# A change to a kernel

A Trainium2 kernel in Tile for eight cores. Each change is traced through the code before it is run; then its result is given, and at the end why.

## The inputs

From the reference program:

~~~python
D_MODEL = 1024
BATCH = 1
SEQ = 512
DEPTH = 2
GRID_W = 64
CTX_LEN = 256
HEAD_DIM = 128
N_Q_HEADS = 4
N_KV_HEADS = 2
ATTN_WIDTH = N_Q_HEADS * HEAD_DIM
KV_WIDTH = N_KV_HEADS * HEAD_DIM
CONV_WIDTH = D_MODEL - ATTN_WIDTH
SHORT_CONV_K = 3
IN_PROJ_WIDTH = ATTN_WIDTH + 2 * KV_WIDTH + 3 * CONV_WIDTH
PROJ_SPLITS = (ATTN_WIDTH,
               ATTN_WIDTH + KV_WIDTH,
               ATTN_WIDTH + 2 * KV_WIDTH,
               ATTN_WIDTH + 2 * KV_WIDTH + CONV_WIDTH,
               ATTN_WIDTH + 2 * KV_WIDTH + 2 * CONV_WIDTH)
Q_BLOCK = 128
ROPE_THETA = 10000.0
POOL_WINDOWS = (2, 4, 8, 16)
N_POOL_GROUPS = len(POOL_WINDOWS)
POOL_GROUP = D_MODEL // N_POOL_GROUPS
D_FF = 2816
FFN_CONV_K = 3
N_MOD = 6
EPS = 1e-6
N_EVEN = (DEPTH + 1) // 2
N_ODD = DEPTH // 2
kernel_name = "hybrid_gqa_shortconv_pool_convglu_dit"
_drawn_inputs = setup_float32
def setup_float32(seed: int = 0) -> dict:
    key = jax.random.key(0)
    ks = jax.random.split(key, 24)
    f32 = jnp.float32
    nrm = lambda k, shape, s: jax.random.normal(k, shape, f32) * s
    d = D_MODEL
    return {
        "x": nrm(ks[0], (BATCH, SEQ, d), 1.0),
        "c": nrm(ks[1], (BATCH, d), 1.0),
        "ctx": nrm(ks[2], (BATCH, CTX_LEN, d), 1.0),
        "c_ctx": nrm(ks[3], (d,), 1.0),
        "ada_w": nrm(ks[4], (DEPTH, d, N_MOD * d), 0.5 * d ** -0.5),
        "ada_b": nrm(ks[5], (DEPTH, N_MOD * d), 0.02),
        "mix_norm": 1.0 + nrm(ks[6], (DEPTH, d), 0.02),
        "ffn_norm": 1.0 + nrm(ks[7], (DEPTH, d), 0.02),
        "even_w_in": nrm(ks[8], (N_EVEN, d, IN_PROJ_WIDTH), d ** -0.5),
        "even_q_gain": 1.0 + nrm(ks[9], (N_EVEN, HEAD_DIM), 0.02),
        "even_k_gain": 1.0 + nrm(ks[10], (N_EVEN, HEAD_DIM), 0.02),
        "even_conv_w": nrm(ks[11], (N_EVEN, SHORT_CONV_K, CONV_WIDTH), SHORT_CONV_K ** -0.5),
        "even_w_out": nrm(ks[12], (N_EVEN, ATTN_WIDTH + CONV_WIDTH, d), (ATTN_WIDTH + CONV_WIDTH) ** -0.5),
        "odd_pool_w": nrm(ks[13], (N_ODD, N_POOL_GROUPS, POOL_GROUP, POOL_GROUP), POOL_GROUP ** -0.5),
        "odd_pool_scale": 1.0 + nrm(ks[14], (N_ODD, d), 0.02),
        "ffn_w_up": nrm(ks[15], (DEPTH, d, 2 * D_FF), d ** -0.5),
        "ffn_conv_w": nrm(ks[16], (DEPTH, FFN_CONV_K, D_FF), FFN_CONV_K ** -0.5),
        "ffn_conv_b": nrm(ks[17], (DEPTH, D_FF), 0.02),
        "ffn_w_down": nrm(ks[18], (DEPTH, D_FF, d), D_FF ** -0.5),
    }
def setup_float32(seed=0):
    import zlib
    import numpy as np
    out = dict(_drawn_inputs(seed))
    spreads = {}
    factors = {'ctx': 7.528,
     'c_ctx': 2.768,
     'mix_norm': 5.342,
     'ffn_norm': 34.449,
     'even_q_gain': 64.0,
     'even_k_gain': 64.0,
     'odd_pool_scale': 64.0,
     'ffn_conv_b': 50.305}
    for name, (base, spread) in spreads.items():
        noise = np.random.default_rng([zlib.crc32(name.encode()), seed]).standard_normal(out[name].shape)
        drawn = base * np.exp(spread * noise) if base else spread * noise
        out[name] = __import__('jax').numpy.asarray(drawn.astype(out[name].dtype))
    for name, factor in factors.items():
        out[name] = (out[name] * factor).astype(out[name].dtype)
    return out
def setup_inputs():
    return {k: jnp.asarray(v).astype(jnp.bfloat16) for k, v in setup_float32(0).items()}
~~~

## The kernel

This version passes the check below.

~~~python
import numpy as np
import ml_dtypes
from concourse import bass, mybir
BF = mybir.dt.bfloat16
F32 = mybir.dt.float32
AL = mybir.AluOpType
AF = mybir.ActivationFunctionType
AX = mybir.AxisListType
RG = [list(range(8))]
EPS = 1e-6
CH = (128, 128, 96)
MESH = ("core_a", "core_b", "hbm")
def input_shard_spec():
    return {
        "c": (None, MESH),
        "c_ctx": (MESH,),
        "ada_w": (None, MESH, None),
        "ffn_w_down": (None, MESH, None),
    }
def _tables():
    inv = 10000.0 ** (-np.arange(0, 64, 2, dtype=np.float64) / 64)
    def rope(tok):
        out = np.zeros((len(tok), 2, 128))
        for i, t in enumerate(tok):
            if t is None:
                out[i, 0] = 1.0
                continue
            for a, pos in enumerate((t // 64, t % 64)):
                ang = pos * inv
                out[i, 0, a * 64:a * 64 + 32] = out[i, 0, a * 64 + 32:a * 64 + 64] = np.cos(ang)
                out[i, 1, a * 64:a * 64 + 32] = -np.sin(ang)
                out[i, 1, a * 64 + 32:a * 64 + 64] = np.sin(ang)
        return out
    tabs = np.zeros((8, 128, 512 + 256 + 256 + 2))
    for r in range(8):
        j = r // 4
        for a in range(2):
            tabs[r, :, a * 256:(a + 1) * 256] = rope([256 * j + 128 * a + p for p in range(128)]).reshape(128, 256)
        tabs[r, :, 512:768] = rope([64 * r + i - 32 if 32 <= i < 96 else None for i in range(128)]).reshape(128, 256)
        for g, w in enumerate((2, 4, 8, 16)):
            for m in range(64):
                t = 64 * r + m
                lo, hi = max(t - w // 2, 0), min(t + w - w // 2, 512)
                for k in range(lo, hi):
                    tabs[r, k - 64 * r + 8, 768 + g * 64 + m] += 1.0 / (hi - lo)
                tabs[r, m + 8, 768 + g * 64 + m] -= 1.0
        tabs[r, :, 1024] = 1.0 if j == 0 else 0.0
        tabs[r, :, 1025] = 1.0 if j == 1 else 0.0
    return tabs.astype(ml_dtypes.bfloat16)
def _body(tc, ins, out, st, bank, tab_d, id_d):
    nc = tc.nc
    V, S, G, T = nc.vector, nc.scalar, nc.gpsimd, nc.tensor
    D = nc.sync.dma_start
    SYNC = mybir.DependencyInfo(mybir.DependencyClass.Sync, mybir.DependencyReason.DATA)
    def gate(dma, on):
        tc.add_manual_dep(dma.ins, on.ins.name, SYNC, reason="paced load")
    def Dg(on, out, in_):
        d = D(out=out, in_=in_)
        if on is not None:
            gate(d, on)
        return d
    x = ins["x"]
    cT = st([128, 2], "cT")
    D(out=cT[:, 0:1], in_=ins["c"].rearrange("o p -> p o"))
    S.dma_start(out=cT[:, 1:2], in_=ins["c_ctx"].rearrange("(p o) -> p o", o=1))
    ident = st([128, 128], "ident")
    S.dma_start(out=ident[:], in_=id_d[:, :])
    S.preload_act_table_set("natural_log_exp_and_others")
    adaA = st([128, 2048], "adaA")
    D(out=adaA[:], in_=ins["ada_w"][0, :, 0:2048])
    pid = nc.sync.partition_id()
    jj = pid // 4
    qq = pid % 4
    gpid = G.partition_id()
    xs = st([97, 1024], "xs")
    G.dma_start(out=xs[32:96, :], in_=x[0, bass.ds(gpid * 64, 64), :])
    G.dma_start(out=xs[0:32, :], in_=ins["ctx"][0, bass.ds(gpid * 32, 32), :])
    D(out=xs[96:97, :], in_=x[0, bass.ds(256 - jj, 1), :])
    xo = st([128, 2, 1024], "xo")
    w_in = ins["even_w_in"][0].rearrange("(b p) n -> p b n", p=128)
    w_kv = [st([128, 8, 256], f"w_kv{i}", tag=f"wk{i}") for i in range(2)]
    D(out=w_kv[0][:, 4:8, :], in_=w_in[:, 4:8, 512:768])
    vecs = st([128, 128], "vecs")
    D(out=vecs[0:96, :], in_=ins["ada_b"].rearrange("l (b c) -> (l b) c", c=128))
    D(out=vecs[96:112, :], in_=ins["mix_norm"].rearrange("l (b c) -> (l b) c", c=128))
    D(out=vecs[112:128, :], in_=ins["ffn_norm"].rearrange("l (b c) -> (l b) c", c=128))
    gains = st([128, 2, 128], "gains")
    D(out=gains[:, 1, :], in_=ins["even_k_gain"][0:1, :].to_broadcast([128, 128]))
    D(out=gains[:, 0, :], in_=ins["even_q_gain"][0:1, :].to_broadcast([128, 128]))
    eps = st([128, 1], "eps", F32)
    V.memset(eps[:], EPS)
    mhalf = st([128, 1], "mhalf", F32)
    V.memset(mhalf[:], -0.5)
    ones = st([128, 128], "ones")
    V.memset(ones[:], 1.0)
    vec2 = st([35, 128], "vec2")
    G.memset(vec2[:], 0.0)
    wz = st([128, 512], "wz")
    V.memset(wz[:], 0.0)
    def warm(n, w=512):
        ps = bank()
        for _ in range(n):
            T.matmul(ps[:, 0:w], lhsT=ones[:], rhs=wz[:, 0:w], start=True, stop=True)
    cf = st([128, 2], "cf", F32)
    V.tensor_scalar(cf[:], cT[:], -1.0, 80.0, AL.mult, AL.min)
    S.activation(cf[:], cf[:], AF.Exp)
    V.tensor_scalar(cf[:], cf[:], 1.0, None, AL.add)
    V.reciprocal(cf[:], cf[:])
    cp = st([128, 2], "cp", F32)
    sc = st([128, 2, 2], "sc")
    V.tensor_tensor(sc[:, :, 0], cf[:], cT[:], AL.mult)
    V.tensor_tensor(cp[:], cf[:], cT[:], AL.mult)
    V.tensor_tensor(sc[:, :, 1], cp[:], sc[:, :, 0], AL.subtract)
    def mods_mm(ada, nblk, nw, name, now=True):
        ps = bank()
        w = 2 * nw
        for b in range(nblk):
            T.matmul(ps[:, b * w:(b + 1) * w], lhsT=ada[:, b * 128:(b + 1) * 128],
                     rhs=sc[:, 0:nw, :].rearrange("p w h -> p (w h)"), start=True, stop=True)
        n = nblk * nw
        mine = st([128, n], name + "m", F32)
        def red():
            return V.tensor_reduce(mine[:], ps[:, 0:2 * n].rearrange("p (c h) -> p c h", h=2), AX.X, AL.add)
        return mine, red() if now else red
    def flagged(name):
        f = st([1, 1], "flag" + name, F32)
        return G.memset(f[:], 0.0)
    flags = {}
    class Exchange:
        def __init__(self, outs, sems, stream):
            self.cm = tc.collective(replica_groups=RG, shared_outs=[t[:] for t in outs], sems=sems, stream=stream)
            self.cc = self.cm.__enter__()
            self.k = 0
            self.todo = []
        def send(self, dst, dst_ap, src_ap, **kw):
            sem = self.cc.sems[self.k]
            self.k += 1
            self.todo.append((sem, self.cc.remote_dma_broadcast_einops(dst_ap, src_ap, remote_sem=sem, **kw), dst))
        def done(self, name=None):
            if name:
                flags[name] = flagged(name)
            for sem, inc, dst in self.todo:
                self.cc.wait_inc(sem, inc, acquire=[dst[:]])
            self.todo = []
        def close(self):
            self.cm.__exit__(None, None, None)
    GATHER = dict(repeat="R p f -> S p R f")
    A2A = dict(rearrange="R p S f -> S p R f")
    def mods_x(ex, every, mine, n, name):
        ex.send(every, every[:], mine[:], **GATHER)
        ex.done(name)
        return st([128, n], name + "r", F32)
    def mods_red(every, red):
        V.tensor_reduce(red[:], every[:].rearrange("p r c -> p c r"), AX.X, AL.add)
    FAP = ((0, 1), (1, 2), (2, 4), (4, 6), (6, 8))
    kT = st([128, 8, 96], "kT")
    vA = st([96, 8, 128], "vA")
    rC = st([128, 8, 80], "rC")
    rA = st([128, 8, 80], "rA")
    mAe, mBe, m2e, mCe = [st([128, 8, n], f"m{i}e", F32) for i, n in (("A", 32), ("B", 8), ("2", 16), ("C", 24))]
    def new_fa(l):
        return [st([128, 8, b - a, 64], f"fa{l}{p}", tag=f"fa{p}") for p, (a, b) in enumerate(FAP)]
    fa0 = new_fa(0)
    exA = Exchange([mAe, kT, vA, rC, rA, mBe, m2e, mCe] + fa0, 13, "A")
    warm(8)
    mAm, gA = mods_mm(adaA, 16, 2, "mA")
    mA = mods_x(exA, mAe, mAm, 32, "mA")
    G.dma_start(out=vec2[8:11, :], in_=ins["even_conv_w"][0, :, bass.ds((gpid % 4) * 128, 128)])
    G.dma_start(out=vec2[0:8, :], in_=ins["odd_pool_scale"].rearrange("l (b c) -> (l b) c", c=128))
    fcw = ins["ffn_conv_w"].rearrange("l t n -> (l t) n")
    def load_fc(c):
        G.dma_start(out=vec2[11 + 6 * c:17 + 6 * c, 0:CH[c]], in_=fcw[:, bass.ds(gpid * 352 + 128 * c, CH[c])])
        G.dma_start(out=vec2[29 + 2 * c:31 + 2 * c, 0:CH[c]], in_=ins["ffn_conv_b"][:, bass.ds(gpid * 352 + 128 * c, CH[c])])
    load_fc(0)
    load_fc(1)
    Dg(gA, w_kv[0][:, 0:4, :], w_in[:, 0:4, 512:768])
    D(out=xo[:, 0, :], in_=x[0, bass.ds(jj * 256, 128), :])
    tabs = st([128, 768], "tabs")
    tabk = st([128, 256], "tabk")
    tab_r = tab_d[bass.ds(pid, 1)].rearrange("o p f -> p (o f)")
    D(out=tabk[:], in_=tab_r[:, 512:768])
    D(out=xo[:, 1, :], in_=x[0, bass.ds(jj * 256 + 128, 128), :])
    D(out=tabs[:, 0:512], in_=tab_r[:, 0:512])
    D(out=tabs[:, 512:768], in_=tab_r[:, 768:1024])
    mkb = st([128, 2], "mkb")
    D(out=mkb[:], in_=tab_r[:, 1024:1026])
    D(out=w_kv[1][:], in_=w_in[:, :, 768:1024])
    w_q = st([128, 8, 128], "w_q")
    D(out=w_q[:], in_=w_in[:, :, bass.ds(qq * 128, 128)])
    w_cv = [st([128, 8, 128], f"w_cv{i}") for i in range(3)]
    def load_cv(i, on=None):
        Dg(on, w_cv[i][:], w_in[:, :, bass.ds(qq * 128 + (1024 + 512 * i), 128)])
    load_cv(1)
    aTx = st([128, 8, 97], "aTx")
    aTo = st([128, 8, 257], "aTo")
    junk = st([128, 1024], "junk")
    junkv = st([128, 1024], "junkv")
    def rms_act(ms, npart):
        S.activation(ms, ms, AF.Ln, bias=eps[0:npart, :])
        S.activation(ms, ms, AF.Exp, scale=-0.5)
    ms_x = st([128, 1], "ms_x", F32)
    ms_xv = st([128, 1], "ms_xv", F32)
    ms_o = st([128, 2], "ms_o", F32)
    S.activation(junk[0:97, 0:640], xs[:, 0:640], AF.Square, scale=1.0 / 32, accum_out=ms_x[0:97, :])
    V.scalar_tensor_tensor(junkv[0:97, 640:1024], xs[:, 640:1024], 1.0 / 1024, xs[:, 640:1024], AL.mult, AL.mult, accum_out=ms_xv[0:97, :])
    V.tensor_scalar(ms_xv[0:97, :], ms_xv[0:97, :], EPS, None, AL.add)
    S.activation(ms_x[0:97, :], ms_x[0:97, :], AF.Ln, bias=ms_xv[0:97, :])
    S.activation(ms_x[0:97, :], ms_x[0:97, :], AF.Exp, scale=-0.5)
    pv = bank()
    T.matmul(pv[:, 0:128], lhsT=vecs[:], rhs=ident[:], start=True, stop=True)
    vT = st([128, 128], "vT", F32)
    V.tensor_copy(vT[:], pv[:, 0:128])
    warm(4)
    dgx = [st([97, 97], f"dgx{i}") for i in range(2)]
    V.tensor_scalar(dgx[0][:], ident[0:97, 0:97], ms_x[0:97, :], None, AL.mult)
    V.scalar_tensor_tensor(dgx[1][:], ident[0:97, 0:97], ms_x[0:97, :], dgx[0][:], AL.mult, AL.subtract)
    px = [bank() for _ in range(2)]
    pxb = [px[blk // 5][:, (blk % 5) * 97:(blk % 5) * 97 + 97] for blk in range(8)]
    XO = (5, 6, 0, 1, 2, 3, 4, 7)
    for blk in range(8):
        for i in range(2):
            T.matmul(pxb[blk], lhsT=xs[:, blk * 128:(blk + 1) * 128], rhs=dgx[i][:], start=(i == 0), stop=(i == 1))
    dgo = st([128, 2, 128], "dgo")
    pxo = [None] * 4
    def xo_trans(hb):
        pxo[hb] = bank()
        for b in range(2):
            blk = hb * 2 + b
            for a in range(2):
                T.matmul(pxo[hb][:, b * 256 + a * 128: b * 256 + a * 128 + 128], lhsT=xo[:, a, blk * 128:(blk + 1) * 128],
                         rhs=dgo[:, a, :], start=True, stop=True)
    def gain_tab(tab, gain, n, gt):
        G.tensor_tensor(gt[0:n, 0, :], tab[0:n, 0, :], gain[0:n, :], AL.mult)
        g4 = gain[0:n, :].rearrange("p (a s f) -> p a s f", a=2, s=2)
        o4 = gt[0:n, 1, :].rearrange("p (a s f) -> p a s f", a=2, s=2)
        t4 = tab[0:n, 1, :].rearrange("p (a s f) -> p a s f", a=2, s=2)
        for s_ in range(2):
            G.tensor_tensor(o4[:, :, s_, :], t4[:, :, s_, :], g4[:, :, 1 - s_, :], AL.mult)
    gk = st([128, 2, 128], "gk", F32)
    gain_tab(tabk[:].rearrange("p (k d) -> p k d", k=2), gains[:, 1, :], 96, gk)
    gq = st([128, 2, 2, 128], "gq", F32)
    for a in range(2):
        gain_tab(tabs[:, a * 256:(a + 1) * 256].rearrange("p (k d) -> p k d", k=2), gains[:, 0, :], 128, gq[:, a])
    load_fc(2)
    mods_red(mAe, mA)
    mA3 = mA[:].rearrange("p (b w) -> p b w", w=2)
    V.tensor_tensor(mA3, mA3, vT[:, 0:16].unsqueeze(2).to_broadcast([128, 16, 2]), AL.add)
    s1 = st([128, 8, 2], "s1", F32)
    V.scalar_tensor_tensor(s1[:], mA3[:, 8:16, :], 1.0, vT[:, 96:104].unsqueeze(2).to_broadcast([128, 8, 2]), AL.add, AL.mult)
    sh1 = mA3[:, 0:8, :]
    ax = st([128, 5, 97], "ax", F32)
    pA = px[0][:, 0:485].rearrange("p (b t) -> p b t", b=5)
    for w, a, b in ((0, 32, 97), (1, 0, 32)):
        V.tensor_tensor(ax[:, :, a:b], pA[:, :, a:b], s1[:, 0:5, w:w + 1].to_broadcast([128, 5, b - a]), AL.mult)
    for w, a, b in ((0, 32, 97), (1, 0, 32)):
        V.tensor_tensor(aTx[:, 0:5, a:b], ax[:, :, a:b], sh1[:, 0:5, w:w + 1].to_broadcast([128, 5, b - a]), AL.add)
    for b in range(5, 8):
        S.activation(aTx[:, b, 32:97], pxb[b][:, 32:97], AF.Identity, bias=sh1[:, b, 0:1], scale=s1[:, b, 0:1])
        S.activation(aTx[:, b, 0:32], pxb[b][:, 0:32], AF.Identity, bias=sh1[:, b, 1:2], scale=s1[:, b, 1:2])
    def xo_evict(hb):
        for b in range(2):
            blk = hb * 2 + b
            if hb % 2 == 0:
                last = V.tensor_scalar(aTo[:, blk, 0:256], pxo[hb][:, b * 256:b * 256 + 256], s1[:, blk, 0:1], sh1[:, blk, 0:1], AL.mult, AL.add)
            else:
                last = S.activation(aTo[:, blk, 0:256], pxo[hb][:, b * 256:b * 256 + 256], AF.Identity, bias=sh1[:, blk, 0:1], scale=s1[:, blk, 0:1])
        return last
    V.scalar_tensor_tensor(junkv[:], xo[:, 0, :], 1.0 / 1024, xo[:, 0, :], AL.mult, AL.mult, accum_out=ms_o[:, 0:1])
    G.tensor_copy(aTo[:, :, 256:257], aTx[:, :, 96:97])
    pk = [bank() for _ in range(2)]
    for i, kb in enumerate(XO):
        for h in range(2):
            T.matmul(pk[h][0:96, 0:128], lhsT=aTx[:, kb, 0:96], rhs=w_kv[0][:, kb, h * 128:(h + 1) * 128], start=(i == 0), stop=(i == 7))
    def rope(ps, C_, S_, n, out_ap, name):
        t1 = st([128, 128], name + "a", F32)
        t2 = st([128, 128], name + "b", F32)
        V.tensor_tensor(t1[0:n], ps, C_, AL.mult)
        p4 = ps.rearrange("p (a s f) -> p a s f", a=2, s=2)
        o4 = t2[0:n, :].rearrange("p (a s f) -> p a s f", a=2, s=2)
        g4 = S_.rearrange("p (a s f) -> p a s f", a=2, s=2)
        for s_ in range(2):
            V.tensor_tensor(o4[:, :, s_, :], p4[:, :, 1 - s_, :], g4[:, :, s_, :], AL.mult)
        V.tensor_tensor(out_ap, t1[0:n], t2[0:n], AL.add)
    kn = st([96, 2, 128], "kn")
    kr = st([96, 2, 128], "kr", F32)
    ms_k = st([96, 2], "ms_k", F32)
    S.activation(junk[:], xo[:, 1, :], AF.Square, scale=1.0 / 32, accum_out=ms_o[:, 1:2])
    def k_square(h):
        S.activation(junk[0:96, 0:128], pk[h][0:96, 0:128], AF.Square, scale=128.0 ** -0.5, accum_out=ms_k[:, h:h + 1])
    def k_rope(h):
        rope(pk[h][0:96, 0:128], gk[0:96, 0, :], gk[0:96, 1, :], 96, kr[:, h, :], f"rk{h}")
    k_square(1)
    k_rope(0)
    k_square(0)
    k_rope(1)
    rms_act(ms_k[:], 96)
    rms_act(ms_o[:], 128)
    warm(6)
    pvv_ = bank()
    for kb in range(8):
        T.matmul(pvv_[0:96, 0:256], lhsT=aTx[:, kb, 0:96], rhs=w_kv[1][:, kb, :], start=(kb == 0), stop=(kb == 7))
    for h in range(2):
        S.activation(kn[:, h, :], kr[:, h, :], AF.Copy, scale=ms_k[:, h:h + 1])
    for a in range(2):
        V.tensor_scalar(dgo[:, a, :], ident[:], ms_o[:, a:a + 1], None, AL.mult)
    pkt = [bank() for _ in range(2)]
    for a in range(2):
        for h in range(2):
            T.matmul(pkt[a][:, h * 96:(h + 1) * 96], lhsT=kn[:, h, :], rhs=ident[0:96, 0:96], start=True, stop=True)
    for hb in range(4):
        xo_trans(hb)
    ksend = st([128, 2, 2, 2, 96], "ksend")
    V.tensor_copy(ksend[:, 0], pkt[0][:, 0:192].rearrange("p (h t) -> p h t", h=2).unsqueeze(2).to_broadcast([128, 2, 2, 96]))
    S.copy(ksend[:, 1], pkt[1][:, 0:192].rearrange("p (h t) -> p h t", h=2).unsqueeze(2).to_broadcast([128, 2, 2, 96]))
    xo_evict(0)
    xo_evict(1)
    xo_evict(2)
    xo_evict(3)
    exA.send(kT, kT[:], ksend[:].rearrange("p a h b t -> p (a h b) t"), **A2A)
    exA.done("K")
    vsend = st([96, 2, 2, 2, 128], "vsend")
    S.copy(vsend[:, 0], pvv_[0:96, 0:256].rearrange("p (h d) -> p h d", h=2).unsqueeze(2).to_broadcast([96, 2, 2, 128]))
    G.tensor_copy(vsend[:, 1], vsend[:, 0])
    exA.send(vA, vA[:], vsend[:].rearrange("p a h b t -> p (a h b) t"), **A2A)
    exA.done("V")
    warm(2)
    pq = [bank() for _ in range(2)]
    for a in range(2):
        for kb in range(8):
            T.matmul(pq[a][:, 0:128], lhsT=aTo[:, kb, a * 128:(a + 1) * 128], rhs=w_q[:, kb, :], start=(kb == 0), stop=(kb == 7))
    load_cv(2, flags["K"])
    load_cv(0)
    xh = st([16, 1024], "xh")
    D(out=xh[0:8, :], in_=x[0, bass.ds((pid * 64 + 504) % 512, 8), :])
    D(out=xh[8:16, :], in_=x[0, bass.ds((pid * 64 + 64) % 512, 8), :])
    w_out = st([128, 8, 1024], "w_out")
    wo_d = ins["even_w_out"][0].rearrange("(b p) n -> p b n", p=128)
    def load_wo(i, on=None):
        Dg(on, w_out[:, 2 * i:2 * i + 2, :], wo_d[:, 2 * i:2 * i + 2, :])
    adaB = st([128, 1024], "adaB")
    adaB2 = st([128, 2048], "adaB2", tag="big0")
    pc = [None] * 3
    def conv_mm(i):
        pc[i] = bank()
        n = 257 if i else 256
        for kb in range(8):
            T.matmul(pc[i][:, 0:n], lhsT=w_cv[i][:, kb, :], rhs=aTo[:, kb, 0:n], start=(kb == 0), stop=(kb == 7))
    qr = st([128, 2, 128], "qr")
    ms_q = st([128, 2], "ms_q", F32)
    pqt = [bank() for _ in range(2)]
    qT = st([128, 256], "qT")
    dq = st([128, 2, 128], "dq")
    for a in range(2):
        S.activation(junk[:, 0:128], pq[a][:, 0:128], AF.Square, scale=128.0 ** -0.5, accum_out=ms_q[:, a:a + 1])
        rms_act(ms_q[:, a:a + 1], 128)
    load_wo(0, flags["V"])
    load_wo(1)
    load_wo(2)
    D(out=adaB[:], in_=ins["ada_w"][0, :, 2048:3072])
    load_wo(3)
    conv_mm(1)
    gc = st([128, 257], "gc", F32)
    mk = st([128, 2], "mk", F32)
    G.tensor_copy(mk[:], mkb[:])
    def q_t(a):
        rope(pq[a][:, 0:128], gq[:, a, 0, :], gq[:, a, 1, :], 128, qr[:, a, :], f"rq{a}")
        V.tensor_scalar(dq[:, a, :], ident[:], ms_q[:, a:a + 1], None, AL.mult)
        T.matmul(pqt[a][:, 0:128], lhsT=qr[:, a, :], rhs=dq[:, a, :], start=True, stop=True)
        S.copy(qT[:, a * 128:(a + 1) * 128], pqt[a][:, 0:128])
    def padded(name, tag=None):
        t = st([128, 528], name, tag=tag)
        G.memset(t[:, 0:8], 0.0)
        G.memset(t[:, 520:528], 0.0)
        return t
    def windows(t):
        b = t[:]
        return bass.AP(tensor=b.tensor, offset=b.offset, ap=[list(b.ap[0]), [64, 8], [1, 80]])
    Lc, La = padded("Lc"), padded("La")
    PT = st([96, 8, 256], "PT")
    SC = 128.0 ** -0.5
    sps = [[bank() for _ in range(2)] for _ in range(2)]
    mx = [st([128, 2], f"mx{a}", F32) for a in range(2)]
    nm = [st([128, 1], f"nm{a}", F32) for a in range(2)]
    P = [st([128, 8, 96], f"P{a}") for a in range(2)]
    sm = [st([128, 2], f"sm{a}", F32) for a in range(2)]
    rs = [st([128, 1], f"rs{a}", F32) for a in range(2)]
    ds_ = [st([128, 128], f"ds{a}") for a in range(2)]
    def scores(a):
        for k2 in range(2):
            T.matmul(sps[a][k2][:, 0:384], lhsT=qT[:, a * 128:(a + 1) * 128], rhs=kT[:, 4 * k2:4 * k2 + 4, :], start=True, stop=True)
    def softmax(a):
        for k2 in range(2):
            V.reduce_max(mx[a][:, k2:k2 + 1], sps[a][k2][:, 0:384], AX.X)
        V.tensor_scalar(nm[a][:], mx[a][:, 0:1], mx[a][:, 1:2], -SC, AL.max, AL.mult)
        for k2 in range(2):
            S.activation(P[a][:, 4 * k2:4 * k2 + 4, :].rearrange("p g t -> p (g t)"), sps[a][k2][:, 0:384], AF.Exp, bias=nm[a][:], scale=SC, accum_out=sm[a][:, k2:k2 + 1])
    def rsum(a):
        V.tensor_tensor(rs[a][:], sm[a][:, 0:1], sm[a][:, 1:2], AL.add)
        V.reciprocal(rs[a][:], rs[a][:])
        V.tensor_scalar(ds_[a][:], ident[:], rs[a][:], None, AL.mult)
    def ptrans(a):
        pt = [bank() for _ in range(2)]
        for k2 in range(2):
            for g in range(4):
                T.matmul(pt[k2][0:96, g * 128:(g + 1) * 128], lhsT=P[a][:, 4 * k2 + g, :], rhs=ds_[a][:], start=True, stop=True)
            o = PT[:, 4 * k2:4 * k2 + 4, a * 128:(a + 1) * 128]
            (V.tensor_copy if k2 == 0 and a == 1 else S.copy)(o, pt[k2][0:96, :].rearrange("p (g t) -> p g t", g=4))
    def pvmm(a):
        po = bank()
        for g in range(8):
            T.matmul(po[:, 0:128], lhsT=vA[:, g, :], rhs=PT[:, g, a * 128:(a + 1) * 128], start=(g == 0), stop=(g == 7))
        return po
    q_t(0)
    scores(0)
    S.copy(gc[:], pc[1][:, 0:257])
    q_t(1)
    scores(1)
    softmax(0)
    softmax(1)
    conv_mm(2)
    conv_mm(0)
    u = st([128, 258], "u", F32)
    uh = st([128, 1], "uh", F32)
    rsum(0)
    V.tensor_tensor(u[:, 1:257], gc[:, 0:256], pc[2][:, 0:256], AL.mult)
    V.tensor_tensor(uh[:], gc[:, 256:257], pc[2][:, 256:257], AL.mult)
    G.tensor_tensor(u[:, 0:1], uh[:], mk[:, 1:2], AL.mult)
    G.tensor_tensor(u[:, 257:258], uh[:], mk[:, 0:1], AL.mult)
    v2T = st([128, 35], "v2T", F32)
    pv2 = bank()
    T.matmul(pv2[:, 0:35], lhsT=vec2[:], rhs=ident[0:35, 0:35], start=True, stop=True)
    S.copy(v2T[:], pv2[:, 0:35])
    cv = st([128, 256], "cv", F32)
    rsum(1)
    ptrans(0)
    G.tensor_scalar(cv[:], u[:, 1:257], v2T[:, 9:10], None, AL.mult)
    ptrans(1)
    V.scalar_tensor_tensor(cv[:], u[:, 0:256], v2T[:, 8:9], cv[:], AL.mult, AL.add)
    V.scalar_tensor_tensor(cv[:], u[:, 2:258], v2T[:, 10:11], cv[:], AL.mult, AL.add)
    V.tensor_tensor(cv[:], cv[:], pc[0][:, 0:256], AL.mult)
    po = [pvmm(a) for a in range(2)]
    for a in range(2):
        for w in range(2):
            o = 8 + 256 * w + 128 * a
            S.activation(La[:, o:o + 128], po[a][:, 0:128], AF.Copy, scale=mk[:, w:w + 1])
    for w in range(2):
        V.tensor_scalar(Lc[:, 8 + 256 * w:264 + 256 * w], cv[:], mk[:, w:w + 1], None, AL.mult)
    xT = st([128, 8, 80], "xT")
    pxt = [bank() for _ in range(2)]
    for src, ks, lo, hi in ((xh, slice(0, 16), 0, 16), (xs, slice(32, 96), 16, 80)):
        for b in range(8):
            T.matmul(pxt[b // 4][:, (b % 4) * 80 + lo:(b % 4) * 80 + hi], lhsT=src[:, b * 128:(b + 1) * 128],
                     rhs=ident[0:16, 0:16] if src is xh else ident[0:97, 32:96], start=True, stop=True)
    for h in range(2):
        p3 = pxt[h][:, 0:320].rearrange("p (b t) -> p b t", b=4)
        S.copy(xT[:, 4 * h:4 * h + 4, 0:8], p3[:, :, 0:8])
        S.copy(xT[:, 4 * h:4 * h + 4, 72:80], p3[:, :, 8:16])
        S.copy(xT[:, 4 * h:4 * h + 4, 8:72], p3[:, :, 16:80])
    mBm, gM = mods_mm(adaB, 8, 1, "mB")
    mB = st([128, 8], "mBr", F32)
    exA.send(rA, rA[:], windows(La), **A2A)
    exA.send(rC, rC[:], windows(Lc), **A2A)
    exA.send(mBe, mBe[:], mBm[:], **GATHER)
    exA.done("E")
    gE = flags["E"]
    w_up = [[st([128, 8, 352], f"w_up{l}{gv}", tag=f"wk{gv}" if l else f"w_up0{gv}") for gv in range(2)] for l in range(2)]
    w_dn = [st([128, 3, 1024], f"w_dn{l}") for l in range(2)]
    def load_dn(l, on):
        Dg(on, w_dn[l][:, 0:2, :], ins["ffn_w_down"][l, 0:256, :].rearrange("(c p) n -> p c n", p=128))
        D(out=w_dn[l][0:96, 2, :], in_=ins["ffn_w_down"][l, 256:352, :])
    def load_up(l, gv, on, k0=0, k1=8):
        wu = ins["ffn_w_up"][l].rearrange("(b p) n -> p b n", p=128)
        Dg(on, w_up[l][gv][:, k0:k1, :], wu[:, k0:k1, bass.ds(pid * 352 + 2816 * gv, 352)])
    Dg(gM, adaB2[:], ins["ada_w"][0, :, 3072:5120])
    load_up(0, 0, None, 0, 5)
    adaC = st([128, 3072], "adaC", tag="big1")
    D(out=adaC[:, 0:1024], in_=ins["ada_w"][0, :, 5120:6144])
    warm(3)
    mC_ = st([128, 4, 80], "mixC")
    mA_ = st([128, 4, 80], "mixA")
    V.tensor_tensor(mA_[:], rA[:, 0:4, :], rA[:, 4:8, :], AL.add)
    pw1 = [bank() for _ in range(4)]
    def wo_mm(m, off):
        for b in range(8):
            for kb in range(4):
                T.matmul(pw1[b // 2][:, (b % 2) * 80:(b % 2) * 80 + 80], lhsT=w_out[:, off + kb, b * 128:(b + 1) * 128], rhs=m[:, kb, :],
                         start=(off == 0 and kb == 0 and b % 2 == 0), stop=(off == 4 and kb == 3 and b % 2 == 1))
    wo_mm(mA_, 0)
    V.tensor_tensor(mC_[:], rC[:, 0:4, :], rC[:, 4:8, :], AL.add)
    mods_red(mBe, mB)
    V.tensor_tensor(mB[:], mB[:], vT[:, 16:24], AL.add)
    wo_mm(mC_, 4)
    m2m, g2m = mods_mm(adaB2, 16, 1, "m2", False)
    s2 = [st([128, 8], f"s2{l}", F32) for l in range(2)]
    PCS = ((0, 512), (512, 896), (896, 1024))
    class Stats:
        def __init__(self, n, name):
            self.n, self.name = n, name
            self.ms = st([n, 4], name + "s", F32)
            self.rs = st([n, 1], name + "r", F32)
            self.xb = st([n, 1024], name)
        def square(self, i, src, w):
            S.activation(junk[0:self.n, 0:w], src, AF.Square, scale=1.0 / 32, accum_out=self.ms[:, i:i + 1])
            if i == 1:
                V.scalar_tensor_tensor(self.ms[:, 3:4], self.ms[:, 0:1], EPS, self.ms[:, 1:2], AL.add, AL.add)
            if i == 2:
                S.activation(self.rs[:], self.ms[:, 2:3], AF.Ln, bias=self.ms[:, 3:4])
                S.activation(self.rs[:], self.rs[:], AF.Exp, scale=-0.5)
    def stats_evict(ps, n, name):
        s_ = Stats(n, name)
        for i, (a, b) in enumerate(PCS):
            s_.square(i, ps[i][0:n, 0:b - a], b - a)
            V.tensor_copy(s_.xb[:, a:b], ps[i][0:n, 0:b - a])
        return s_.xb, s_.rs
    class RowsT:
        def __init__(self, n, l):
            self.n, self.l = n, l
            self.x = st([128, 8, n], f"xT{l}")
            self.sq = st([128, 8, n], f"sqT{l}", tag="sqT")
            self.ps = bank()
        def square(self, a, b):
            n = self.n
            S.activation(self.sq[:, a:b, :], self.x[:, a:b, :], AF.Square, scale=1.0 / 32)
            for k in range(a, b):
                T.matmul(self.ps[:, 0:n], lhsT=ones[:], rhs=self.sq[:, k, :], start=(k == 0), stop=(k == 7))
        def gathered(self, off, ex, fa):
            l = self.l
            rs = st([128, 64], f"rsT{l}", F32, tag="rsT")
            S.activation(rs[:], self.ps[:, off:off + 64], AF.Ln, bias=eps[:])
            S.activation(rs[:], rs[:], AF.Exp, scale=-0.5)
            z = st([128, 8, 64], f"zT{l}", F32, tag="zT")
            fT = [st([128, b - a, 64], f"fT{l}{p}") for p, (a, b) in enumerate(FAP)]
            for p, (b0, b1) in enumerate(FAP):
                if b0 in (0, 2, 4):
                    e = b0 + (4 if b0 == 4 else 2)
                    V.tensor_tensor(z[:, b0:e, :], self.x[:, b0:e, off:off + 64], rs[:].unsqueeze(1).to_broadcast([128, e - b0, 64]), AL.mult)
                for b in range(b0, b1):
                    if b % 2 == 0:
                        V.tensor_scalar(fT[p][:, b - b0, :], z[:, b, :], s2[l][:, b:b + 1], sh2[l][:, b:b + 1], AL.mult, AL.add)
                    else:
                        S.activation(fT[p][:, b - b0, :], z[:, b, :], AF.Identity, bias=sh2[l][:, b:b + 1], scale=s2[l][:, b:b + 1])
            S.preload_act_table(AF.Silu)
            for p in range(len(FAP)):
                ex.send(fa[p], fa[p][:].rearrange("p r b t -> p r (b t)"), fT[p][:].rearrange("p b t -> p (b t)"), **GATHER)
            ex.done(f"F{l}")
            return flags[f"F{l}"]
    def ffn(fa, l, yl, halo, ry, ex, between=None):
        of = {b: (fa[p], b - b0) for p, (b0, b1) in enumerate(FAP) for b in range(b0, b1)}
        pg = [bank() for _ in range(3)]
        for kb in range(8):
            for c in range(3):
                T.matmul(pg[c][0:CH[c], :], lhsT=w_up[l][0][:, kb, 128 * c:128 * c + CH[c]], rhs=of[kb][0][:, :, of[kb][1], :], start=(kb == 0), stop=(kb == 7))
        hs, cvts, pvs = [], [], []
        for c in range(3):
            n = CH[c]
            pvv = bank()
            for kb in range(8):
                T.matmul(pvv[0:n, :], lhsT=w_up[l][1][:, kb, 128 * c:128 * c + n], rhs=of[kb][0][:, :, of[kb][1], :], start=(kb == 0), stop=(kb == 7))
            pvs.append(pvv)
        if between:
            between()
        for c in range(3):
            n = CH[c]
            w = [v2T[0:n, 11 + 6 * c + 3 * l + t:12 + 6 * c + 3 * l + t] for t in range(3)]
            bcol = v2T[0:n, 29 + 2 * c + l:30 + 2 * c + l]
            cvt = st([128, 512], f"cvt{l}{c}", F32, tag=f"cvt{c}")
            S.activation(cvt[0:n, :], pg[c][0:n, :], AF.Identity, bias=bcol, scale=w[1])
            V.scalar_tensor_tensor(cvt[0:n, 1:512], pg[c][0:n, 0:511], w[0], cvt[0:n, 1:512], AL.mult, AL.add)
            V.scalar_tensor_tensor(cvt[0:n, 0:511], pg[c][0:n, 1:512], w[2], cvt[0:n, 0:511], AL.mult, AL.add)
            cvts.append(cvt)
        for c in range(3):
            n = CH[c]
            si = st([128, 512], f"si{l}{c}", tag=f"si{c}")
            S.activation(si[0:n, :], cvts[c][0:n, :], AF.Silu)
            h = st([128, 512], f"h{l}{c}", tag=f"h{c}")
            V.tensor_tensor(h[0:n, :], si[0:n, :], pvs[c][0:n, :], AL.mult)
            hs.append(h)
        if l == 0:
            S.preload_act_table_set("natural_log_exp_and_others")
        def dn(b, py, cs):
            for c in cs:
                T.matmul(py[:], lhsT=w_dn[l][0:CH[c], c, b * 128:(b + 1) * 128], rhs=hs[c][0:CH[c], :], start=(c == 0), stop=(c == 2))
        def dn_evict(b, py):
            o = yl[b][:, 8:520] if halo else yl[b][:]
            S.activation(o, py[:], AF.Copy, scale=g2[l][:, b:b + 1])
        pys = [bank() for _ in range(3)]
        for b in range(3):
            dn(b, pys[b], (0, 1))
        for b in range(3):
            dn(b, pys[b], (2,))
            dn_evict(b, pys[b])
        for b in range(3, 7):
            py = bank()
            dn(b, py, (0, 1, 2))
            dn_evict(b, py)
        for k in range(2):
            py = bank()
            cs = slice(256 * k, 256 * k + 256)
            for c in range(3):
                T.matmul(py[:, 0:256], lhsT=w_dn[l][0:CH[c], c, 896:1024], rhs=hs[c][0:CH[c], cs], start=(c == 0), stop=(c == 2))
            o = 8 * halo + 256 * k
            S.activation(yl[7][:, o:o + 256], py[:, 0:256], AF.Copy, scale=g2[l][:, 7:8])
        for b in range(8):
            src = windows(yl[b]) if halo else yl[b][:].rearrange("p (s t) -> p s t", s=8)
            ex.send(ry[b], ry[b][:], src, **A2A)
        ex.done(f"R{l}")
    class Reduce:
        def __init__(self, ry, rows, n, banks):
            self.ry, self.rows, self.n, self.banks = ry, rows, n, banks
            self.ps = [bank() for _ in banks]
            self.where = {b: self.ps[k][0:n, i * 128:(i + 1) * 128] for k, bl in enumerate(banks) for i, b in enumerate(bl)}
            self.left = [len(bl) for bl in banks]
            self.rd = {}
        def dve(self, b):
            self.rd[b] = st([128, 80], f"rd{b}")
            with nc.allow_low_precision(reason="the sum is rounded once, as the partial rows are"):
                V.tensor_reduce(self.rd[b][:, 0:self.n], self.ry[b][:].rearrange("p r t -> p t r"), AX.X, AL.add)
        def pairs(self, b):
            self.rd[b] = st([128, 4, 80], f"rp{b}")
            n = self.n
            V.tensor_tensor(self.rd[b][:, :, 0:n], self.ry[b][:, 0:4, :], self.ry[b][:, 4:8, :], AL.add)
        def residual(self, k):
            for b in self.banks[k]:
                T.matmul(self.where[b], lhsT=self.rows[:, b, :], rhs=ident[:], start=(b == self.banks[k][0]), stop=False)
        def add(self, b):
            k = [b in bl for bl in self.banks].index(True)
            self.left[k] -= 1
            if b in self.rd and b < 4:
                T.matmul(self.where[b], lhsT=self.rd[b][:, 0:self.n], rhs=ident[:], start=False, stop=(self.left[k] == 0))
                return
            src, m = (self.rd[b], 4) if b in self.rd else (self.ry[b], 8)
            for r in range(m):
                T.matmul(self.where[b], lhsT=src[:, r, 0:self.n], rhs=ident[:], start=False, stop=(self.left[k] == 0 and r == m - 1))
    g2 = [None, None]
    warm(4)
    r1 = RowsT(80, 0)
    tg0 = st([128, 3, 80], "tg0", F32)
    for b in range(5, 8):
        S.activation(tg0[:, b - 5, :], pw1[b // 2][:, (b % 2) * 80:(b % 2) * 80 + 80], AF.Copy, scale=mB[:, b:b + 1])
    for b in range(5):
        V.scalar_tensor_tensor(r1.x[:, b, :], pw1[b // 2][:, (b % 2) * 80:(b % 2) * 80 + 80], mB[:, b:b + 1], xT[:, b, :], AL.mult, AL.add)
        if b == 3:
            r1.square(0, 4)
    gD = g2m()
    V.tensor_tensor(r1.x[:, 5:8, :], tg0[:], xT[:, 5:8, :], AL.add)
    m2 = mods_x(exA, m2e, m2m, 16, "m2")
    mods_red(m2e, m2)
    V.tensor_tensor(m2[:], m2[:], vT[:, 24:40], AL.add)
    V.scalar_tensor_tensor(s2[0][:], m2[:, 8:16], 1.0, vT[:, 112:120], AL.add, AL.mult)
    r1.square(4, 8)
    sh2 = [m2[:, 0:8], None]
    Dg(gD, adaC[:, 1024:3072], ins["ada_w"][1, :, 1024:3072])
    warm(4)
    gF = r1.gathered(8, exA, fa0)
    warm(4)
    mCm, _ = mods_mm(adaC, 24, 1, "mC")
    warm(3)
    mC = mods_x(exA, mCe, mCm, 24, "mC")
    exA.close()
    ry0 = [st([128, 8, 80], f"ry0{b}", tag=f"ry{b}") for b in range(8)]
    mDe = st([128, 8, 24], "mDe", F32)
    exR = Exchange(ry0 + [mDe], 9, "R")
    adaD = st([128, 3072], "adaD", tag="big0")
    g2[0] = mC[:, 0:8]
    load_up(0, 0, gF, 5, 8)
    load_up(0, 1, None)
    load_dn(0, flags["mC"])
    pw = st([128, 8, 256], "pw")
    D(out=pw[:], in_=ins["odd_pool_w"][0].rearrange("g (k p) e -> p (g k) e", p=128))
    D(out=adaD[:], in_=ins["ada_w"][1, :, 3072:6144])
    load_up(1, 0, None)
    load_up(1, 1, None)
    s1b = st([128, 8], "s1b", F32)
    gps = st([128, 8], "gps", F32)
    def vec_layer1():
        mods_red(mCe, mC)
        V.tensor_tensor(mC[:, 0:8], mC[:, 0:8], vT[:, 40:48], AL.add)
        V.tensor_tensor(mC[:, 8:24], mC[:, 8:24], vT[:, 56:72], AL.add)
        V.tensor_tensor(gps[:], mC[:, 16:24], v2T[:, 0:8], AL.mult)
        V.scalar_tensor_tensor(s1b[:], mC[:, 8:16], 1.0, vT[:, 104:112], AL.add, AL.mult)
        for k in range(8):
            G.tensor_scalar(pws[:, k, :], pw[:, k, :], s1b[:, k:k + 1], None, AL.mult)
    yl0 = [padded(f"yl0{b}", f"yl{b}") for b in range(8)]
    pws = st([128, 8, 256], "pws")
    ffn(fa0, 0, yl0, True, ry0, exR, vec_layer1)
    load_dn(1, flags["R0"])
    red0 = Reduce(ry0, r1.x, 80, ((0, 1, 2, 3), (4, 5, 6), (7,)))
    for b in range(4):
        red0.dve(b)
    for b in range(4, 7):
        red0.pairs(b)
    for k in range(3):
        red0.residual(k)
    for b in range(8):
        red0.add(b)
    px2 = red0.ps
    x2, rs2 = stats_evict(px2, 80, "x2")
    mDm, _ = mods_mm(adaD, 24, 1, "mD")
    mD = mods_x(exR, mDe, mDm, 24, "mD")
    exR.close()
    fa1 = new_fa(1)
    exF = Exchange(fa1, 5, "A")
    sh2[1] = mD[:, 0:8]
    g2[1] = mD[:, 16:24]
    x2T = st([128, 8, 64], "x2T")
    for h in range(2):
        ps = bank()
        for b in range(4):
            T.matmul(ps[:, b * 64:(b + 1) * 64], lhsT=x2[:, (4 * h + b) * 128:(4 * h + b + 1) * 128], rhs=ident[0:80, 8:72], start=True, stop=True)
        S.copy(x2T[:, 4 * h:4 * h + 4, :], ps[:, 0:256].rearrange("p (b t) -> p b t", b=4))
    PR = st([80, 256], "PR")
    V.tensor_scalar(PR[:], tabs[0:80, 512:768], rs2[:], None, AL.mult)
    ppl = [bank() for _ in range(2)]
    for b in range(8):
        T.matmul(ppl[b // 4][:, (b % 4) * 64:(b % 4) * 64 + 64], lhsT=x2[:, b * 128:(b + 1) * 128], rhs=PR[:, (b // 2) * 64:(b // 2) * 64 + 64], start=True, stop=True)
    plT = st([128, 8, 64], "plT")
    for h in range(2):
        (V.tensor_copy if h == 0 else S.copy)(plT[:, 4 * h:4 * h + 4, :], ppl[h][:, 0:256].rearrange("p (b t) -> p b t", b=4))
    px3_ = [bank() for _ in range(4)]
    r3 = RowsT(64, 1)
    for b in range(8):
        g_, e = b // 2, b % 2
        for k2 in range(2):
            T.matmul(px3_[g_][:, e * 64:(e + 1) * 64], lhsT=pws[:, 2 * g_ + k2, e * 128:(e + 1) * 128], rhs=plT[:, 2 * g_ + k2, :], start=(k2 == 0), stop=(k2 == 1))
    tg = st([128, 3, 64], "tg", F32)
    for b in range(5, 8):
        S.activation(tg[:, b - 5, :], px3_[b // 2][:, (b % 2) * 64:(b % 2) * 64 + 64], AF.Copy, scale=gps[:, b:b + 1])
    for b in range(5):
        V.scalar_tensor_tensor(r3.x[:, b, :], px3_[b // 2][:, (b % 2) * 64:(b % 2) * 64 + 64], gps[:, b:b + 1], x2T[:, b, :], AL.mult, AL.add)
        if b == 3:
            r3.square(0, 4)
    V.tensor_tensor(r3.x[:, 5:8, :], tg[:], x2T[:, 5:8, :], AL.add)
    r3.square(4, 8)
    mods_red(mDe, mD)
    V.tensor_tensor(mD[:], mD[:], vT[:, 72:96], AL.add)
    V.scalar_tensor_tensor(s2[1][:], mD[:, 8:16], 1.0, vT[:, 120:128], AL.add, AL.mult)
    r3.gathered(0, exF, fa1)
    exF.close()
    ry1 = [st([128, 8, 64], f"ry1{b}", tag=f"ry{b}") for b in range(8)]
    oa = [st([64, 8, 256], f"oa{h}", tag=("big0", "big1", "w_up00", "w_up01")[h]) for h in range(4)]
    exO = Exchange(ry1 + oa, 12, "R")
    warm(6)
    yl1 = [st([128, 512], f"yl1{b}", tag=f"yl{b}") for b in range(8)]
    ffn(fa1, 1, yl1, False, ry1, exO)
    red1 = Reduce(ry1, r3.x, 64, ((0, 1), (2, 3), (4, 5), (6, 7)))
    oh = [st([64, 256], f"oh{h}") for h in range(4)]
    red1.dve(0)
    red1.dve(1)
    red1.dve(2)
    red1.dve(3)
    red1.residual(0)
    red1.add(0)
    red1.add(1)
    V.tensor_copy(oh[0][:], red1.ps[0][0:64, 0:256])
    for b in range(4, 7):
        red1.pairs(b)
    red1.residual(1)
    red1.add(2)
    red1.residual(2)
    red1.residual(3)
    red1.add(3)
    S.copy(oh[1][:], red1.ps[1][0:64, 0:256])
    red1.add(4)
    red1.add(5)
    S.copy(oh[2][:], red1.ps[2][0:64, 0:256])
    red1.add(6)
    red1.add(7)
    S.copy(oh[3][:], red1.ps[3][0:64, 0:256])
    for h in range(4):
        exO.send(oa[h], oa[h][:], oh[h][:], **GATHER)
    exO.done()
    exO.close()
    od = out[0].rearrange("(r t) c -> t r c", t=64)
    for h in range(4):
        D(out=od[:, :, h * 256:(h + 1) * 256], in_=oa[h][:])
def kernel(tc, ins, outs):
    nc = tc.nc
    out = outs[0]
    tab_d = nc.inline_tensor(_tables(), name="core_tables")
    id_d = nc.inline_tensor(np.eye(128).astype(ml_dtypes.bfloat16), name="ident_table")
    with tc.sbuf_pool(name="sb", bufs=1) as sb, tc.psum_pool(name="ps", bufs=8) as pp:
        n_ps = [0]
        def bank():
            n_ps[0] += 1
            return pp.tile([128, 512], F32, name=f"pb{n_ps[0]}", tag="b")
        def st(shape, name, dt=BF, tag=None):
            return sb.tile(shape, dt, name=name, tag=tag or name)
        ET = mybir.EngineType
        with tc.manual_schedule(engines={ET.PE, ET.Activation, ET.DVE, ET.SP, ET.Pool}):
            _body(tc, ins, out, st, bank, tab_d, id_d)
~~~

## The check

Each version is built for the chip and then run in the instruction-level simulator with its race detector on. The run must end, and the outputs must be finite and agree with the reference within bounds. A version can fail by a data race, a semaphore race, a deadlock, NaN or inf, wrong values, a read of memory that it has not written, or a refusal by the build. The simulator fills memory that was never written with NaN and refuses most reads of bytes that still belong to an earlier tile. Tile gives a tile its slot at its first write; tiles of one tag take their slots in the order in which the code first writes them, while other ready work may be reordered; a deadlock over slots is found when the kernel is built.

## Change 1, to the kernel above

~~~diff
--- before.py
+++ after.py
@@ -1,5 +1,7 @@
 import numpy as np
 import ml_dtypes
+from concourse.libnrt import PhysicalAddress, physical_to_logical_core_id
+from concourse.kernels.custom_comms.operand import get_peer_info
 from concourse import bass, mybir
 BF = mybir.dt.bfloat16
 F32 = mybir.dt.float32
@@ -766,9 +768,19 @@
     red1.add(6)
     red1.add(7)
     S.copy(oh[3][:], red1.ps[3][0:64, 0:256])
-    for h in range(4):
-        exO.send(oa[h], oa[h][:], oh[h][:], **GATHER)
-    exO.done()
+    for arm in tc.SwitchCoreId([mybir.EngineType.Pool]):
+        core = int(arm) % 128
+        chip = core - core % 8
+        peers = {physical_to_logical_core_id(chip + p, arm.node_id_4) % 8: PhysicalAddress.from_phys(chip + p, node_id=arm.node_id_4) for p in range(8)}
+        masks = {r: get_peer_info(pa, peers[0]).peer_dma_mask for r, pa in peers.items()}
+        total = sum(bin(m).count("1") for m in masks.values())
+        me = arm.logical % 8
+        for h in range(4):
+            exO.cc.remote_dma(oa[h][:, me, :], oh[h][:], remote_sem=exO.cc.sems[8 + h], pid=peers[0].pnc,
+                              routing_id=peers[0].rid, dma_engine_mask=masks[me])
+        if me == 0:
+            for h in range(4):
+                exO.cc.wait_inc(exO.cc.sems[8 + h], total, acquire=[oa[h][:]])
     exO.close()
     od = out[0].rearrange("(r t) c -> t r c", t=64)
     for h in range(4):
~~~

### Trace

1. Hunks in order.
   - Imports: `PhysicalAddress`, `physical_to_logical_core_id`, `get_peer_info`. No memory is touched.
   - Tail of `_body`: the four `exO.send(oa[h], oa[h][:], oh[h][:], **GATHER)` and `exO.done()` go. A per-core switch on Pool replaces them. In each arm there are four `exO.cc.remote_dma` from `oh[h]` to `oa[h][:, me, :]` at `peers[0]`, with sems 8 to 11, and a `wait_inc` only where `me == 0`. Tiles: `oa[0..3]` (tags `big0`, `big1`, `w_up00`, `w_up01`) and `oh[0..3]`. No PSUM bank, tag or tile size changes.

2. Semaphore indices. `exO = Exchange(ry1 + oa, 12, "R")` gives 12 semaphores. `ffn(fa1, 1, ...)` calls `ex.send(ry[b], ...)` for b = 0..7, which takes `self.cc.sems[0]` to `sems[7]`, and `ex.done("R1")` waits on those and empties `todo`. The new code uses `sems[8 + h]`, so 8, 9, 10 and 11. The last index is 11 of 12, and none repeats one that ry1 used. The indices match those the removed loop would have taken.

3. Shapes. `oh[h]` is [64, 256] bf16. `oa[h]` is [64, 8, 256], so `oa[h][:, me, :]` is [64, 256] for me = 0, 3 and 7. Source and destination match, 64 partitions with 512 contiguous bytes each. The last sender writes columns 7*256 to 8*256, the end of the row, so nothing leaves the tile. The eight senders write disjoint pieces. SBUF is a legal memory for both ends of a DMA.

4. Producers of `oh`. `V.tensor_copy(oh[0][:], ...)` and three `S.copy(oh[h][:], ...)` precede the switch, and the remote DMAs name `oh[h][:]` as source, so a tracked read-after-write edge exists from Vector and Scalar to Pool. The DMA must carry that wait to its issuing sequencer, and dependency tracking supplies it. This closes on the tile access itself.

5. Count on core 0. For each logical r, `masks[r]` is the DMA mask from peer r to `peers[0]`, and sender `me` passes `dma_engine_mask=masks[me]`. `total` sums the set bits over all eight r, including r = 0. If a remote DMA adds one per engine in its mask, core 0's `sems[8]` receives exactly `total` from eight sends. The Trainium skill's DMA page describes a completion as one strongly ordered +1 per participating engine, so a full-sum wait has the right form: it is not satisfied until every sender's share has arrived. The helper's own units and `rid` handling are left out, so the constant itself is not settled from the printed lines. Each of the four semaphores serves one h, so no increment of one h can meet the wait of another.

6. Is core 0's `oa` slot free when a peer writes? `oa` reuses `big0` (adaB2, then adaD), `big1` (adaC) and the two `w_up0` slots. `exO` opens with `shared_outs` that include `oa`, before the second FFN. Its ready signals are for that list. Every sender reaches this tail only after `ex.done("R1")`, which needs all eight peers' sends of ry1 on the same collective. adaD's last reader is `mods_mm(adaD, 24, 1, "mD")` and `w_up[0]` was last read in layer 0, both before the mD exchange, which closes before exO opens. No late reader of the old bytes is found on core 0.

7. Who writes `oa` on the other cores? Take core 1. Its arm has me = 1: four sends whose destination is `pid=peers[0].pnc`, so they land in core 0's `oa`. Core 1 sends nothing to itself. Core 3 and core 7 also address `peers[0]`. Hence no DMA in the whole program lands in `oa` of cores 1 to 7. The removed broadcast with `repeat="R p f -> S p R f"` delivered to every receiver; the replacement delivers to one.

8. Who reads it there? After the switch stand unchanged lines outside any arm:
   `for h in range(4): D(out=od[:, :, h * 256:(h + 1) * 256], in_=oa[h][:])`.
   They run on all eight cores. On core 0 they follow the wait: the `acquire=[oa[h][:]]` makes the arm the writer, and the Sync-queue DMA depends on Pool. On core 1 the arm contains no `wait_inc`, and the DMA reads 64 x 8 x 256 elements of `oa[0]` that nothing has written under that name.

9. What bytes are they? On core 1 `oa[0]` lies over the slot last filled by adaD, `oa[1]` over adaC, and `oa[2]`, `oa[3]` over the layer-0 up weights. Those are other tiles' bytes. The check refuses most reads of bytes that still belong to an earlier tile, so the refusal likely comes at the first store on a core other than 0. Were the refusal missing, core 1's `out` would hold weights, finite and wrong.

10. Can the store on cores 1 to 7 be harmless? That would need the check to look at core 0 alone and the simulator to let the stale read pass there. `out` is written in full by each core with no core condition on the `D`, and nothing printed says that only core 0's result counts. The guard `if me == 0` shows the intent that only core 0 should assemble the output, but the stores are not guarded with it. The question stays open only for how cores 1 to 7 are judged.

11. Deadlock. Cores 1 to 7 have no `wait_inc` in the arm. Core 0 waits for eight sends per semaphore, and each arm emits its four before any `wait_inc`, core 0 included. No wait cycle is visible. `exO.close()` runs on all cores; what its exit checks for semaphores never waited on in seven arms is left out.

12. Weighing. The indices, shapes, slot reuse and wait structure on core 0 hold. The certain fault on every schedule is the read of `oa` on cores 1 to 7, whose bytes belong to earlier tiles. Second comes wrong values on those cores if the stale read were allowed. A pass would need seven cores' outputs and reads to be disregarded. The forecast is a refused read of another tile's data.

Verdict before the run: it reads memory that it has not written, or goes out of bounds (chance of passing: 27 in 100).

### Result

The version read memory that it had not written, or went out of bounds.

~~~text
concourse.bass_interp.WorkerFailure: Worker process crashed during simulation: 2 (exit code 1), 3 (exit code 1), 4 (exit code 1), 5 (exit code 1), 6 (exit code 1), 7 (exit code 1), 8 (exit code 1)
Worker 2 raised RuntimeError: Attempt to read data for sbuf tensor oa0_1295 (id: 209) accessed memory that's potentially conflicting with
- adaD_886 (line 799, id: 146)
(The other workers' errors are in this exception's `raised`, and on stderr.)
~~~

## Trying a fix

Steps 8 and 9 found this fault: workers 2 to 8, likely cores 1 to 7, fail, and the printed error, worker 2's, sets `oa0_1295` against `adaD_886`, both on tag `big0`. The stores must stand only where `me == 0` and its `wait_inc` do.

~~~diff
--- before.py
+++ after.py
@@ -769,4 +769,5 @@
     red1.add(7)
     S.copy(oh[3][:], red1.ps[3][0:64, 0:256])
+    od = out[0].rearrange("(r t) c -> t r c", t=64)
     for arm in tc.SwitchCoreId([mybir.EngineType.Pool]):
         core = int(arm) % 128
@@ -782,8 +783,6 @@
             for h in range(4):
                 exO.cc.wait_inc(exO.cc.sems[8 + h], total, acquire=[oa[h][:]])
+                G.dma_start(out=od[:, :, h * 256:(h + 1) * 256], in_=oa[h][:])
     exO.close()
-    od = out[0].rearrange("(r t) c -> t r c", t=64)
-    for h in range(4):
-        D(out=od[:, :, h * 256:(h + 1) * 256], in_=oa[h][:])
 def kernel(tc, ins, outs):
     nc = tc.nc
~~~

Cores 1 to 7 no longer read `oa`. On core 0 each store is issued from Pool, the engine that the switch covers, and waits for the arm's `total` on its own semaphore. The main risk is that cores 1 to 7 now leave `out` unwritten, which fails if their outputs are compared. A wrong `total`, hidden so far, is a smaller risk. Shapes and tile space stay as they were. Chance of passing: 60 in 100.

The patched version passed the check.

The run confirms that core 0's arm receives its four tiles, that `total` suffices there, and that the check accepts `out` left unwritten on cores 1 to 7; the patched version was not run on a chip. The patch cures the fault. It keeps the send to one core, moves the stores from Sync to Pool ahead of `exO.close()`, and leaves seven cores without a result, which the sends of change 1 had already stopped delivering to them.

## Why change 1 failed

The deciding rule comes from the check: most reads of bytes that still belong to an earlier tile are refused, these stores' read among them. The kernel before the change used the same stores, but its `GATHER` sends pushed to every receiver and `exO.done()` acquired `oa` on every core. After the change no send lands in `oa` on cores 1 to 7, but the stores there still read it. Whether an `out` left unwritten on seven cores would matter on a chip was not run.

The trace in hindsight. Steps 7 and 8 decided it, and step 9 named the reported pair.

Step 2's "`ex.done("R1")` waits on those" is false: `wait_inc` executes nothing here and makes later accesses of the acquired buffers wait. Step 6's "reaches this tail only after `ex.done("R1")`" and step 11's "Core 0 waits for eight sends per semaphore" lean on the same error; each send is ordered instead by its own `oh[h]`, which is computed from `ry1[2h]` and `ry1[2h + 1]`, each filled by all eight peers. Step 8's "the Sync-queue DMA depends on Pool" is false: the store waits for the announced count.

Step 5 left the helper's units open and step 10 left the judging of seven cores open. The pass of the patched version settles both in the simulator: `total` suffices, and an `out` that cores 1 to 7 never write is accepted.

To carry over. When an all-core gather becomes a send to one core inside a core switch, check every read of the buffer on the cores that receive no data, since their tile has no writer unless they fill it themselves.
